# A transformer-style block with recurrent, attention, feed-forward and expert layers

A Trainium2 kernel in raw Bass, and a series of changes to it. Each change is traced through the code, then its result is given.

The sync engine streams weight tiles of 128 rows into four slots of `raw`; ScalarE and GpSimd split each tile into `whi` and `wlo`, and the tensor engine multiplies them with split activations such as `xh` and `xl` into PSUM banks. VectorE and ScalarE carry the results into `arena`, whose columns are used by several layouts in turn that start at `shared`, and at the end by `G` and the `fin_` buffers. The root-mean-square factors come from `rstd` on GpSimd, which raises a scaled sum of squares to the power held in `neghalf`. In the expert phase VectorE builds one-hot rows, the tensor engine multiplies four of them at a time into `bank[0]` or `bank[1]`, and ScalarE copies each bank into `arena` as `G`. Counting semaphores such as `lo_done`, `tile_used`, `onehot` and `g_copied0` order the engines.

## The inputs

The reference program's inputs, by name, type and shape:

~~~text
x: float32 [1, 256, 1024]
w_in: float32 [1, 1024, 3072]
w_out: float32 [1, 1024, 1024]
norm_mix: float32 [1, 1024]
norm_mlp: float32 [1, 1024]
lru_conv_w: float32 [1, 4, 256]
lru_conv_b: float32 [1, 256]
lru_wa: float32 [1, 4, 64, 64]
lru_ba: float32 [1, 256]
lru_wx: float32 [1, 4, 64, 64]
lru_bx: float32 [1, 256]
lru_lambda: float32 [1, 256]
hg_lower_bounds: float32 [1, 256]
hg_norm_w: float32 [1, 64]
lru_out_norm: float32 [1, 256]
att_out_norm: float32 [1, 512]
w_ff1: float32 [1, 1024, 4096]
w_ff2: float32 [1, 4096, 1024]
norm_final: float32 [1024]
c_2: float32 [1, 1024]
w_ada_2: float32 [1, 1024, 6144]
b_ada_2: float32 [1, 6144]
norm1_w_2: float32 [1, 1024]
w_in_2: float32 [1, 1024, 7184]
w_alpha_up_2: float32 [1, 16, 512]
b_alpha_2: float32 [1, 512]
gla_norm_w_2: float32 [1, 1024]
sgu_ln_w_2: float32 [1, 1024]
sgu_ln_b_2: float32 [1, 1024]
sgu_w_2: float32 [1, 8, 128, 128]
sgu_b_2: float32 [1, 8, 128]
w_out_2: float32 [1, 1024, 1024]
norm2_w_2: float32 [1, 1024]
peer_w_q_2: float32 [1, 1024, 2048]
peer_keys1_2: float32 [1, 128, 128]
peer_keys2_2: float32 [1, 128, 128]
peer_down_2: float32 [1, 16384, 1024]
peer_up_2: float32 [1, 16384, 1024]
final_norm_w_2: float32 [1024]
~~~

## The kernel

This version passes the check below. Parts that the changes do not touch are left out, as marked.

~~~python
import concourse.bass as bass
from concourse import mybir
from concourse.alu_op_type import AluOpType as ALU
from contextlib import ExitStack
import numpy as np
F32 = mybir.dt.float32
F32R = mybir.dt.float32r
U32 = mybir.dt.uint32
ACT = mybir.ActivationFunctionType
AX = mybir.AxisListType
P = 128
D = 1024
T = 256
TT = T // P
KC = D // P
EPS = 1e-6
LOG_TINY = float(np.log(np.float32(1e-30)))
NEXP_ROWS = 128
R = 4
N_IN_F, N_IN_M, N_WOUT, N_FFN, N_IN2_F, N_IN2_M, N_WOUT2, N_WQ, N_PEER = 16, 8, 8, 32, 8, 48, 8, 16, NEXP_ROWS
T_IN_F = 0
T_IN_M = T_IN_F + N_IN_F
T_WOUT = T_IN_M + N_IN_M
T_FFN = T_WOUT + N_WOUT
# ... lines 25 to 27 left out
T_WQ = T_WOUT2 + N_WOUT2
T_PEER = T_WQ + N_WQ
T_END = T_PEER + 2 * N_PEER
N_ADA = 48
GROUPS = ["mix_T", "in_M", "y_T", "wout", "mlp_T", "ffn", "in2_T", "m_v", "m_r", "m_ga", "m_gb",
          "m_su", "m_sv", "merged_T", "wout2", "wq_T", "peer"]
TRANSPOSES = ["mix_T", "y_T", "mlp_T", "in2_T", "merged_T", "wq_T"]
READ_OUT = {"in_M": "in_m", "wout": "x1_done", "ffn": "x2_done", "m_v": "v_out", "m_r": "r_out",
            "m_ga": "ga_out", "m_gb": "gb_out", "m_su": "su_out", "m_sv": "sv_out", "wout2": "x3_done"}
def acc_freed(group, bank):
    before = GROUPS[:GROUPS.index(group)]
    if not before or group == "peer":
        return None
    last = before[-1]
    return ("turned_xg", turn(last[:-2], 4, bank + 1)) if last in TRANSPOSES else (READ_OUT[last], bank + 1)
def acc_filled(group, bank):
    before = GROUPS[:GROUPS.index(group)]
    return sum(4 if g in TRANSPOSES else 3 for g in before) + bank + 1
COLS = {}
_at = 0
# ... lines 48 to 51 left out
NCOLS = _at
LEVELS = [1, 2, 4, 8, 16, 32, 64]
PAIRS = [(a, b) for a in range(16) for b in range(16) if (a + 1) * (b + 1) <= 16]
NPAIR = len(PAIRS)
TURNS = ["mix", "y", "mlp", "in2", "merged", "wq"]
SQUARES = ["mix", "lru", "att", "mlp", "fin", "in2", "sgv", "wq", "last"]
ROOTS = ["mix", "hg", "lru", "att", "mlp", "fin", "in2", "sgv", "gla", "wq", "last"]
def turn(name, per, n):
    return per * TURNS.index(name) + n
def squared(name, n=2):
    return 2 * SQUARES.index(name) + n
def rooted(name):
    return ROOTS.index(name) + 1
class Steps:
    def __init__(self, eng, sem):
        self.eng, self.sem, self.n = eng, sem, 0
    def __call__(self, ins):
        ins.then_inc(self.sem, 1)
        self.n += 1
        return self.n
    def sync(self):
        self.eng.wait_ge(self.sem, self.n)
def build(nc, x, stream, ada, cols, rows, lru_w, hgmask, causal, alibi, iota, walr, wup, sguw, keys, out):
    ctx = ExitStack()
    with ctx:
        def sb(name, shape, dt=F32):
            return ctx.enter_context(nc.sbuf_tensor(name, shape, dt))
        sems = {}
        def S(name):
            if name not in sems:
                sems[name] = ctx.enter_context(nc.semaphore(name))
            return sems[name]
        raw = sb("raw", [P, R, 1024])
        whi = sb("whi", [P, R, 1024], F32R)
        wlo = sb("wlo", [P, R, 1024], F32R)
        xh = sb("xh", [P, KC, T], F32R)
        xl = sb("xl", [P, KC, T], F32R)
        ua = sb("ua", [P, 2, T])
        uh = sb("uh", [P, 2, T], F32R)
        ul = sb("ul", [P, 2, T], F32R)
        xs = sb("xs", [P, TT * D])
        ident = sb("ident", [P, P])
        col = sb("col", [P, NCOLS])
        st = sb("st", [P, 64])
        mod = sb("mod", [P, 48])
        arena = sb("arena", [P, 32768])
        xres = xs[:, :].rearrange("p (a d) -> p a d", a=TT)
        i1T, i2T, gT = (xs[:, 256 * j:256 * (j + 1)] for j in range(3))
        oneA = xs[:, 768:1280].rearrange("p (r n) -> p r n", r=4)
        oneB = xs[:, 1280:1792].rearrange("p (r n) -> p r n", r=4)
        iot = xs[:, 1792:1920]
        x_spill = nc.dram_tensor("x_spill", [P, TT * D], F32, kind="Internal").ap()
        g_spill = nc.dram_tensor("g_spill", [P, D], F32, kind="Internal").ap()
        top = [0]
        def take(n, *dims):
            a = arena[:, top[0]:top[0] + n]
            top[0] += n
            assert top[0] <= 32768, top[0]
            if len(dims) == 2:
                a = a.rearrange("p (a b) -> p a b", a=dims[0])
            if len(dims) == 3:
                a = a.rearrange("p (a b c) -> p a b c", a=dims[0], b=dims[1])
            return a
        xn = take(2048, TT, D)
        xg = take(2048, KC, T)
        tmp = take(1024)
        ones = take(128)
        neghalf = st[:, 48:56]
        shared = top[0]
        zF = take(4096, 16, T)
        zM = take(2048, TT, D)
        y = take(2048, TT, D)
        adar = take(4096, R, 1024)
        lw = take(256, 4, 64)
        sil = take(8)
        c8 = take(2)
        tiny = take(16)
        xc, la, lb_, lc, ld, gy = (take(512, 2, T) for _ in range(6))
        ri = take(1024, 4, T)
        hk, hq, hb, h1, h2 = (take(512, 2, T) for _ in range(5))
        hdec = take(1024, 2, 512)
        hQ = take(1024, 2, 512)
        hK = take(1024, 2, 512)
        sg = take(512, 2, 256)
        att = take(1024, 8, P)
        attx = take(512, 4, P)
        msk = take(1024, 8, P)
        ali = take(384)
        sc, pp, pT = (t_.rearrange("p a b -> p (a b)")[:, 0:768].rearrange("p (a b) -> p a b", a=2)
                      for t_ in (hdec, hQ, hK))
        nmx, psm, prs = take(16), take(16), take(16)
        hss, hrs = take(8), take(8)
        top[0] = shared
        qk = take(2048, 8, T)
        mv, mr, mga, mgb, msu, msv = (take(2048, TT, D) for _ in range(6))
        t1, t2, t3, tG = (take(1024, 4, T) for _ in range(4))
        AT = take(1536, 12, P)
        go = take(2048, TT, D)
        rw = take(3072, 3, D)
        sgw = take(1024, 8, P)
        caus = take(128)
# ... lines 153 to 181 left out
        G = arena[:, :].rearrange("p (t n) -> p t n", t=T)
        fin_x = arena[:, 0:2048].rearrange("p (a d) -> p a d", a=TT)
        fin_t = arena[:, 2048:4096].rearrange("p (a d) -> p a d", a=TT)
        fin_g = arena[:, 4096:5120]
        fin_w = arena[:, 5120:6144]
        fin_o = arena[:, 6144:8192].rearrange("p (a d) -> p a d", a=TT)
        bank = [ctx.enter_context(nc.psum_tensor(f"bank{i}", [P, 512], F32)) for i in range(8)]
        def c_(name, j=None, n=1):
            a, b = COLS[name]
            return col[:, a:b] if j is None else col[:, a + j:a + j + n]
        def s_(k, n=2):
            return st[:, 2 * k:2 * k + n]
        SS = dict(mix=0, lru=1, att=2, mlp=3, fin=4, n1=5, sgm=6, sgv=7, n2=8, last=9, sgs=10)
        RS_AT = 12
        raw_full = [S(f"raw_full{s}") for s in range(R)]
        ada_full = [S(f"ada_full{s}") for s in range(R)]
        hi_done, lo_done, tile_used = S("hi_done"), S("lo_done"), S("tile_used")
        acc_ready = S("acc_ready")
        ada_used = S("ada_used")
        block = ctx.enter_context(nc.Block())
        @block.sync
        def _(sp):
            def tile(slot, row, free):
                if free is not None:
                    sp.wait_ge(lo_done, free)
                sp.dma_start(raw[:, slot, :], stream[bass.ds(row, P), :]).then_inc(raw_full[slot], 16)
            sp.dma_start(xs[:, :], x).then_inc(S("x_in"), 16)
            sp.dma_start(col[:, :], cols).then_inc(S("col_in"), 16)
            sp.dma_start(ident[:, :], iota[:, P:2 * P]).then_inc(S("ident_in"), 16)
            for n in range(R):
                tile(n, n * P, None)
            sp.dma_start(lw.rearrange("p a b -> p (a b)"), lru_w).then_inc(S("consts1_in"), 16)
            sp.dma_start(msk.rearrange("p a b -> p (a b)").bitcast(U32), hgmask).then_inc(S("consts1_in"), 16)
            sp.dma_start(tmp, rows[:, 0:D].to_broadcast([P, D])).then_inc(S("consts1_in"), 16)
            sp.dma_start(ali, alibi).then_inc(S("consts1_in"), 16)
            with sp.Fori(0, (T_FFN - R) // R) as i:
                for u in range(R):
                    tile(u, i * (R * P) + (R + u) * P, i * R + (u + 1))
            for n in range(R):
                sp.dma_start(adar[:, n, :], ada[n * P:(n + 1) * P, :]).then_inc(ada_full[n], 16)
            with sp.Fori(0, N_ADA // R - 1) as i:
                for u in range(R):
                    sp.wait_ge(ada_used, i * R + (u + 1))
                    sp.dma_start(adar[:, u, :], ada[bass.ds(i * (R * P) + (R + u) * P, P), :])\
                        .then_inc(ada_full[u], 16)
            with sp.Fori(0, (T_IN2_F + 8 - T_FFN) // R) as i:
                for u in range(R):
                    tile(u, i * (R * P) + (T_FFN + u) * P, i * R + (T_FFN - R + u + 1))
            sp.wait_ge(S("fin_done"), 2)
            sp.dma_start(wal.rearrange("p a b -> p (a b)"), walr).then_inc(S("consts2_in"), 16)
            sp.dma_start(wupt, wup).then_inc(S("consts2_in"), 16)
            sp.dma_start(rw.rearrange("p a b -> p (a b)"), rows[:, D:4 * D].to_broadcast([P, 3 * D]))\
                .then_inc(S("consts2_in"), 16)
            sp.dma_start(sgw.rearrange("p a b -> p (a b)"), sguw).then_inc(S("consts2_in"), 16)
            sp.dma_start(caus, causal).then_inc(S("consts2_in"), 16)
            with sp.Fori(0, (T_WQ - T_IN2_F) // R) as i:
                for u in range(R):
                    tile(u, i * (R * P) + (T_IN2_F + 8 + u) * P, i * R + (T_IN2_F + 8 - R + u + 1))
            sp.wait_ge(S("unturned"), turn("wq", 2, 2))
            sp.dma_start(x_spill, xs[:, :]).then_inc(S("spilled"), 16)
            sp.wait_ge(S("gates_done"), 4)
            sp.dma_start(g_spill, gate2).then_inc(S("spilled"), 16)
            sp.wait_ge(S("spilled"), 32)
            sp.dma_start(iot, iota[:, 0:P]).then_inc(S("iota_in"), 16)
            sp.wait_ge(S("turned_lo"), turn("wq", 4, 4))
            sp.dma_start(ky.rearrange("p a b -> p (a b)"), keys).then_inc(S("keys_in"), 16)
            with sp.Fori(0, (T_END - T_WQ - 8) // R) as i:
                for u in range(R):
                    tile(u, i * (R * P) + (T_WQ + 8 + u) * P, i * R + (T_WQ + 8 - R + u + 1))
            sp.wait_ge(S("peer_gated"), N_PEER)
            sp.dma_start(fin_x.rearrange("p a d -> p (a d)"), x_spill).then_inc(S("last_in"), 16)
            sp.dma_start(fin_g, g_spill).then_inc(S("last_in"), 16)
            sp.dma_start(fin_w, rows[:, 4 * D:5 * D].to_broadcast([P, D])).then_inc(S("last_in"), 16)
            for tt in range(TT):
                sp.wait_ge(S("out_done"), tt + 1)
                sp.dma_start(out[tt * P:(tt + 1) * P, :], fin_o[:, tt, :]).then_inc(S("stored"), 16)
            sp.wait_ge(S("stored"), 16 * TT)
        @block.gpsimd
        def _(pool):
            def lo(slot, count):
                pool.wait_ge(hi_done, count)
                nc.gpsimd.tensor_tensor(wlo[:, slot, :], raw[:, slot, :], whi[:, slot, :].bitcast(F32),
                                        ALU.subtract).then_inc(lo_done, 1)
            def los(a, b):
                with pool.Fori(0, (b - a) // R) as i:
                    for u in range(R):
                        lo((a + u) % R, i * R + (a + u + 1))
            own = Steps(pool, S("pool_steps"))
            def rstd(sem, count, src, dst, n, scale, done):
                pool.wait_ge(sem, count)
                own(nc.gpsimd.tensor_scalar(dst, src, scale, EPS, ALU.mult, ALU.add))
                own.sync()
                nc.gpsimd.tensor_tensor(dst, dst, neghalf[:, 0:n], ALU.pow).then_inc(done, 1)
            def rs(name):
                return st[:, 2 * (RS_AT + SS[name]):2 * (RS_AT + SS[name]) + 2]
            own(nc.gpsimd.memset(neghalf, -0.5))
            nc.gpsimd.memset(ones, 1.0).then_inc(S("ones_set"), 1)
            own.sync()
            rstd(S("squares"), squared("mix"), s_(SS["mix"]), rs("mix"), 2, 1.0 / D, S("roots"))
            for n in range(R):
                lo(n, n + 1)
            los(R, T_WOUT + R)
            rstd(S("hg_ss"), 1, hss, hrs, 8, 1.0 / 64, S("roots"))
            rstd(S("squares"), squared("lru"), s_(SS["lru"]), rs("lru"), 2, 1.0 / 256, S("roots"))
            rstd(S("squares"), squared("att"), s_(SS["att"]), rs("att"), 2, 1.0 / 512, S("roots"))
            los(T_WOUT + R, T_FFN + R)
            rstd(S("squares"), squared("mlp"), s_(SS["mlp"]), rs("mlp"), 2, 1.0 / D, S("roots"))
# ... lines 289 to 299 left out
        def _(act):
            def hi(slot, group, used):
                act.wait_ge(raw_full[slot], group * 16 + 16)
                if used is not None:
                    act.wait_ge(tile_used, used)
                nc.scalar.activation(whi[:, slot, :], raw[:, slot, :], ACT.Copy).then_inc(hi_done, 1)
            def his(a, b):
                with act.Fori(0, (b - a) // R) as i:
                    for u in range(R):
                        hi((a + u) % R, i + (a + u) // R, i * R + (a + u + 1 - R))
            own = Steps(act, S("act_steps"))
            def sums(src, tt, n, scratch, dst, done):
                nc.scalar.activation(scratch[:, tt, 0:n], src, ACT.Square, accum_out=dst[:, tt:tt + 1])\
                    .then_inc(done, 1)
            def upper(name):
                for b in range(4):
                    act.wait_ge(S("turned_xg"), turn(name, 4, b + 1))
                    nc.scalar.activation(xh[:, 2 * b:2 * b + 2, :], xg[:, 2 * b:2 * b + 2, :], ACT.Copy)\
                        .then_inc(S("turned_hi"), 1)
            act.wait_ge(S("x_in"), 16)
# ... lines 320 to 329 left out
            act.wait_ge(S("in_f"), 16)
            nc.scalar.activation(hk, zF[:, 6:8, :], ACT.Sigmoid, scale=-1.0).then_inc(S("hk_done"), 1)
            nc.scalar.activation(hq, zF[:, 4:6, :], ACT.Sigmoid).then_inc(S("hq_sig"), 1)
            act.wait_ge(S("in_m"), 4)
            nc.scalar.activation(sg, zM[:, :, 256:512], ACT.Sigmoid).then_inc(S("sg_sig"), 1)
            act.wait_ge(S("gy_arg"), 1)
            nc.scalar.activation(ld, gy, ACT.Sigmoid, scale=2.0 * 0.7978845608028654).then_inc(S("gy_sig"), 1)
# ... lines 337 to 379 left out
            his(T_WOUT + R, T_FFN + R)
            act.wait_ge(S("x1_done"), 4)
            for tt in range(TT):
                sums(xres[:, tt, :], tt, D, xn, s_(SS["mlp"]), S("squares"))
            upper("mlp")
            def unit(slot, used, freed, func, done):
                act.wait_ge(tile_used, used)
                if freed is not None:
                    act.wait_ge(S(done + "_lo"), freed)
                nc.scalar.activation(ua[:, slot, :], bank[4 + slot][:, 0:T], func).then_inc(S(done + "_act"), 1)
            def units(base, count, func, name, ahead):
                def his_of(i, n0):
                    for n in (base + 3 + n0 * 2, base + 4 + n0 * 2):
                        if ahead or n < T_END:
                            hi(n % R, i + n // R if i is not None else n // R,
                               i * R + (n + 1 - R) if i is not None else n + 1 - R)
# ... lines 396 to 433 left out
            def read_out(group, tiles_end, dst, func, sum_to=None):
                for b in range(4):
                    if b < 3:
                        act.wait_ge(acc_ready, acc_filled(group, b))
                    else:
                        act.wait_ge(tile_used, tiles_end)
                    extra = {} if sum_to is None else dict(accum_out=sum_to[:, b:b + 1])
                    last = nc.scalar.activation(dst[:, b // 2, (b % 2) * 512:(b % 2 + 1) * 512], bank[b][:, :],
                                                func, **extra)
                    last.then_inc(S(READ_OUT[group]), 1)
# ... lines 444 to 471 left out
            with act.Fori(0, T // 8) as i:
                for b in range(2):
                    act.wait_ge(S("onehot_used"), i * 8 + (4 * b + 4))
                    nc.scalar.activation(arena[:, bass.ds(i * 1024 + 512 * b, 512)], bank[b][:, :], ACT.Copy)\
                        .then_inc(S(f"g_copied{b}"), 1)
            units(T_PEER, N_PEER, ACT.Gelu, "peer", False)
            act.wait_ge(S("x4_done"), 4)
            for tt in range(TT):
                sums(fin_x[:, tt, :], tt, D, fin_o, s_(SS["last"]), S("squares"))
        @block.tensor
        def _(pe):
            def f_tile(slot, count, dst):
                pe.wait_ge(lo_done, count)
                for k in range(KC):
                    h_, l_ = whi[:, slot, k * P:(k + 1) * P], wlo[:, slot, k * P:(k + 1) * P]
                    nc.tensor.matmul(dst, h_, xh[:, k, :], start=(k == 0), stop=False)
                    nc.tensor.matmul(dst, h_, xl[:, k, :], start=False, stop=False)
                    last = nc.tensor.matmul(dst, l_, xh[:, k, :], start=False, stop=(k == KC - 1))
                last.then_inc(tile_used, 1)
            def m_tile(slot, count, ah, al, group=None, final=False):
                pe.wait_ge(lo_done, count)
                for b in range(4):
                    tt, half = b // 2, b % 2
# ... lines 495 to 506 left out
            def m_group(a, group):
                for k in range(KC):
                    m_tile((a + k) % R, a + k + 1, xh[:, k, :], xl[:, k, :], group if k == 0 else None, k == KC - 1)
            def transposes(group, name, src):
                pe.wait_ge(S("unturned"), turn(name, 2, 2))
                for b in range(4):
                    freed = acc_freed(group, b)
                    if freed:
                        pe.wait_ge(S(freed[0]), freed[1])
                    for j in range(2):
                        for tt in range(TT):
                            k = 2 * b + j
                            last = nc.tensor.transpose(bank[b][:, j * T + tt * P:j * T + (tt + 1) * P],
                                                       src[:, tt, k * P:(k + 1) * P], ident[:, :])
                    last.then_inc(acc_ready, 1)
            pe.wait_ge(S("ident_in"), 16)
            transposes("mix_T", "mix", xn)
            pe.wait_ge(S("turned_lo"), turn("mix", 4, 4))
            for n in range(2):
                f_tile(n, n + 1, bank[4 + n][:, 0:T])
# ... lines 527 to 543 left out
            def ada_tiles(a, b):
                with pe.Fori(a // R, b // R) as i:
                    for u in range(R):
                        pe.wait_ge(ada_full[u], i * 16 + 16)
                        for k in range(KC):
                            last = nc.tensor.matmul(bank[3][:, bass.ds(i * R + u, 1)],
                                                    adar[:, u, k * P:(k + 1) * P], sil[:, k:k + 1],
                                                    start=(k == 0), stop=(k == KC - 1))
                        last.then_inc(ada_used, 1)
            pe.wait_ge(S("in_m"), 4)
            pe.wait_ge(S("sil_done"), 1)
            ada_tiles(0, 16)
# ... lines 556 to 593 left out
            def a_scores(h):
                ps = slice(64 * (h % 2), 64 * (h % 2) + 64)
                if h >= 2:
                    pe.wait_ge(S("a_max"), h - 1)
                q_, k_ = zF[ps, 8 + h // 2, :], zF[ps, 12 + h // 2, :]
                nc.tensor.matmul(bank[6 + h % 2][:, 0:128], q_[:, 0:P], k_[:, 0:P], start=True, stop=True)
                nc.tensor.matmul(bank[6 + h % 2][:, 128:384], q_[:, P:T], k_, start=True, stop=True)\
                    .then_inc(S("a_sc"), 1)
# ... lines 602 to 604 left out
            for h in range(8):
# ... lines 606 to 618 left out
                nc.tensor.matmul(bank[1][:, o_], pT[:, h % 2, 128:256], zM[:, 0, v_], start=True, stop=False)
                nc.tensor.matmul(bank[1][:, o_], pT[:, h % 2, 256:384], zM[:, 1, v_], start=False, stop=True)\
                    .then_inc(S("a_o"), 1)
            pe.wait_ge(S("lru_h"), 1)
# ... lines 623 to 630 left out
            transposes("y_T", "y", y)
            pe.wait_ge(S("turned_lo"), turn("y", 4, 4))
            m_group(T_WOUT, "wout")
            transposes("mlp_T", "mlp", xn)
            pe.wait_ge(S("turned_lo"), turn("mlp", 4, 4))
            def pairs(base, count, group, name):
                def m_of(slot, count_, u, ready, **kw):
                    pe.wait_ge(S(name + "_lo"), ready)
                    m_tile(slot, count_, uh[:, u, :], ul[:, u, :], **kw)
                f_tile(base % R, base + 1, bank[4][:, 0:T])
                f_tile((base + 1) % R, base + 2, bank[5][:, 0:T])
                m_of((base + 2) % R, base + 3, 0, 1, group=group)
                with pe.Fori(0, (count - 2) // 2) as j:
                    for u in range(2):
                        pe.wait_ge(S(name + "_act"), j * 2 + (1 + u))
                        f_tile((base + 3 + 2 * u) % R, j * 4 + (base + 4 + 2 * u), bank[4 + u][:, 0:T])
                        m_of((base + 4 + 2 * u) % R, j * 4 + (base + 5 + 2 * u), (1 + u) % 2, j * 2 + (2 + u))
                n = base + 2 * count - 1
                m_of(n % R, n + 1, (count - 1) % 2, count, final=True)
            pairs(T_FFN, N_FFN, "ffn", "ffn")
            transposes("in2_T", "in2", xn)
            pe.wait_ge(S("turned_lo"), turn("in2", 4, 4))
            for n in range(2):
                f_tile((T_IN2_F + n) % R, T_IN2_F + n + 1, bank[4 + n][:, 0:T])
# ... lines 655 to 665 left out
            for h in range(4):
                last = nc.tensor.matmul(bank[6 + h // 2][:, (h % 2) * T:(h % 2 + 1) * T], wupt[:, h * P:(h + 1) * P],
                                        alT, start=True, stop=True)
            last.then_inc(S("z_mm"), 1)
            m_group(T_IN2_M + 8, "m_r")
            for g in range(2):
# ... lines 672 to 674 left out
                for k in range(KC):
                    last = nc.tensor.matmul(bank[4 + k // 4][:, (k % 4) * P:(k % 4 + 1) * P], ones, dg[:, k * P:(k + 1) * P],
                                            start=True, stop=True)
                    if k % 4 == 3:
                        last.then_inc(S("gate_mm"), 1)
# ... lines 680 to 682 left out
            for tt in range(TT):
                for h in range(4):
                    last = nc.tensor.matmul(bank[4 + tt][:, h * P:(h + 1) * P], t3[:, h, tt * P:(tt + 1) * P],
                                            t2[:, h, tt * P:(tt + 1) * P], start=True, stop=True)
                last.then_inc(S("g_sc"), 1)
            for h in range(4):
                last = nc.tensor.matmul(bank[6][:, h * P:(h + 1) * P], t1[:, h, 0:P], t1[:, h, P:T],
                                        start=True, stop=True)
            last.then_inc(S("g_sc"), 1)
            m_group(T_IN2_M + 24, "m_gb")
# ... lines 693 to 695 left out
            for tt in range(TT):
                for h in range(4):
                    dst = bank[4 + 2 * tt + h // 2][:, (h % 2) * T:(h % 2 + 1) * T]
                    last = nc.tensor.matmul(dst, AT[:, 4 * tt + h, :], mv[:, tt, h * T:(h + 1) * T],
                                            start=True, stop=(tt == 0))
                    if tt:
                        last = nc.tensor.matmul(dst, AT[:, 8 + h, :], mv[:, 0, h * T:(h + 1) * T],
                                                start=False, stop=True)
            last.then_inc(S("gla_o"), 1)
            pe.wait_ge(S("sgw_masked"), 1)
            pe.wait_ge(S("sv_done"), 2)
            pe.wait_ge(S("o_out"), 8)
            for tt in range(TT):
                for g in range(8):
                    last = nc.tensor.matmul(bank[4 + 2 * tt + g // 4][:, (g % 4) * P:(g % 4 + 1) * P], sgw[:, g, :],
                                            msv[:, tt, g * P:(g + 1) * P], start=True, stop=True)
                    if g % 4 == 3:
                        last.then_inc(S("sgu_mm"), 1)
            transposes("merged_T", "merged", go)
            pe.wait_ge(S("turned_lo"), turn("merged", 4, 4))
            m_group(T_WOUT2, "wout2")
            transposes("wq_T", "wq", xn)
            pe.wait_ge(S("turned_lo"), turn("wq", 4, 4))
            for n in range(2):
                f_tile((T_WQ + n) % R, T_WQ + n + 1, bank[4 + n][:, 0:T])
            for n in range(2, R):
                pe.wait_ge(S("pq_out"), n - 1)
                f_tile((T_WQ + n) % R, T_WQ + n + 1, bank[4 + n % 2][:, 0:T])
            with pe.Fori(0, N_WQ // R - 1) as i:
                for u in range(R):
                    pe.wait_ge(S("pq_out"), i * R + (R + u - 1))
                    f_tile(u, i * R + (T_WQ + R + u + 1), bank[4 + u % 2][:, 0:T])
            pe.wait_ge(S("keys_in"), 16)
            pe.wait_ge(S("pq_out"), 16)
            for q in range(8):
                if q >= 4:
                    pe.wait_ge(S("sc_out"), q - 3)
                for j in range(4):
                    n = 4 * q + j
                    tt, m = n // 16, n % 16
                    last = nc.tensor.matmul(bank[q % 4][:, j * P:(j + 1) * P], pq[:, m, tt * P:(tt + 1) * P],
                                            ky[:, m % 2, :], start=True, stop=True)
                last.then_inc(S("sc_mm"), 1)
            pe.wait_ge(S("chosen"), 1)
            for j, src in enumerate((t1f, t2f, tg)):
                for tt in range(TT):
                    last = nc.tensor.transpose(bank[4 + j // 2][:, (j % 2) * T + tt * P:(j % 2) * T + (tt + 1) * P],
                                               src[:, 8 * tt:8 * tt + 8, :], ident[:, :])
            last.then_inc(S("chosen_T"), 1)
            with pe.Fori(0, T // 8) as i:
                for b in range(2):
                    if b:
                        pe.wait_ge(S("g_copied1"), i)
                    else:
                        pe.wait_ge(S("g_copied0"), i)
                    for j in range(4):
                        pe.wait_ge(S("onehot"), i * 8 + (4 * b + j + 1))
                        nc.tensor.matmul(bank[b][:, j * P:(j + 1) * P], oneB[:, j, :], oneA[:, j, :],
                                         start=True, stop=True).then_inc(S("onehot_used"), 1)
            pe.wait_ge(S("g_copied1"), T // 8)
            pairs(T_PEER, N_PEER, "peer", "peer")
        @block.vector
        def _(v):
            own = Steps(v, S("dve_steps"))
            tst, tsc, ttt, stt = nc.vector.tensor_tensor, nc.vector.tensor_scalar, nc.vector.tensor_tensor, \
                nc.vector.scalar_tensor_tensor
            def rs(name, tt):
                a = 2 * (RS_AT + SS[name]) + tt
                return st[:, a:a + 1]
            def scaled(name, key):
                v.wait_ge(S("roots"), rooted(name))
                for tt in range(TT):
                    tsc(xn[:, tt, :], xres[:, tt, :], rs(key, tt), None, ALU.mult).then_inc(S("unturned"), 1)
            def turned(group, name, gains, shifts=None):
                for b in range(4):
                    v.wait_ge(acc_ready, acc_filled(group, b))
                    for j in range(2):
                        k = 2 * b + j
                        src = bank[b][:, j * T:(j + 1) * T]
                        if gains is None:
                            ins = nc.vector.tensor_copy(xg[:, k, :], src)
                        elif shifts is None:
                            ins = tsc(xg[:, k, :], src, gains[:, k:k + 1], None, ALU.mult)
                        else:
                            ins = tsc(xg[:, k, :], src, gains[:, k:k + 1], shifts[:, k:k + 1], ALU.mult, ALU.add)
                        if j:
                            ins.then_inc(S("turned_xg"), 1)
                for b in range(4):
                    v.wait_ge(S("turned_hi"), turn(name, 4, b + 1))
                    last = ttt(xl[:, 2 * b:2 * b + 2, :], xg[:, 2 * b:2 * b + 2, :],
                               xh[:, 2 * b:2 * b + 2, :].bitcast(F32), ALU.subtract)
                    last.then_inc(S("turned_lo"), 1)
            def filled(group, b, tiles_end):
                if b < 3:
                    v.wait_ge(acc_ready, acc_filled(group, b))
                else:
                    v.wait_ge(tile_used, tiles_end)
            v.wait_ge(S("col_in"), 16)
# ... lines 794 to 812 left out
            def chunks(a, n, dst, j0, done, scale=None):
                with v.Fori(0, n // 2) as i:
                    for u in range(2):
                        v.wait_ge(tile_used, i * 2 + (a + u + 1))
                        d_ = dst[:, bass.ds(i * 2 + (j0 + u), 1), :]
                        src = bank[4 + u][:, 0:T].unsqueeze(1)
                        if scale is None:
                            nc.vector.tensor_copy(d_, src).then_inc(done, 1)
                        else:
                            tsc(d_, src, scale, None, ALU.mult).then_inc(done, 1)
            chunks(T_IN_F, 8, zF, 0, S("in_f"))
            chunks(T_IN_F + 8, 4, zF, 8, S("in_f"), 0.125)
            chunks(T_IN_F + 12, 4, zF, 12, S("in_f"))
            for b in range(4):
                filled("in_M", b, T_WOUT)
                nc.vector.tensor_copy(zM[:, b // 2, (b % 2) * 512:(b % 2 + 1) * 512], bank[b][:, :])\
                    .then_inc(S("in_m"), 1)
            v.wait_ge(S("in_f"), 16)
            for c in range(2):
                own(tsc(xc[:, c, :], zF[:, c, :], c_("convw", 4 * c + 3), c_("convb", c), ALU.mult, ALU.add))
            for j in (2, 1, 0):
                own.sync()
                for c in range(2):
                    last = stt(xc[:, c, 3 - j:T], zF[:, c, 0:T - 3 + j], c_("convw", 4 * c + j),
                               xc[:, c, 3 - j:T], ALU.mult, ALU.add)
                    if j:
                        own(last)
            last.then_inc(S("xc_done"), 1)
            own(ttt(gy, zF[:, 2:4, :], zF[:, 2:4, :], ALU.mult)); own.sync()
            own(tsc(gy, gy, 0.044715, 1.0, ALU.mult, ALU.add)); own.sync()
            ttt(gy, gy, zF[:, 2:4, :], ALU.mult).then_inc(S("gy_arg"), 1)
            f_ = zF[:, 6:8, :]
            stt(h1, f_, -1.0, f_, ALU.mult, ALU.max).then_inc(S("hf_abs"), 1)
            v.wait_ge(S("hq_sig"), 1)
            own(ttt(hq, hq, zF[:, 4:6, :], ALU.mult))
            v.wait_ge(S("sg_sig"), 1)
            own(ttt(sg, sg, zM[:, :, 256:512], ALU.mult))
            v.wait_ge(S("gy_sig"), 1)
            own(ttt(gy, zF[:, 2:4, :], ld, ALU.mult))
            v.wait_ge(S("hf_ln"), 1)
            own(stt(h1, f_, 0.0, h1, ALU.min, ALU.subtract)); own.sync()
# ... lines 854 to 869 left out
            def level_diff(l):
                h = LEVELS[l]
                if l >= 2:
                    v.wait_ge(S("h_qk"), l)
                g_ = bf.rearrange("p (a n) -> p a n", n=2 * h)
                ttt(hdec[:, l % 2, :].rearrange("p (a n) -> p a n", n=2 * h), g_,
                    g_[:, :, h - 1:h].to_broadcast([P, 256 // h, 2 * h]), ALU.subtract).then_inc(S("h_diff"), 1)
            def level_qk(l):
                h = LEVELS[l]
                v.wait_ge(S("h_dec"), l + 1)
                if l >= 2:
                    v.wait_ge(S("h_sc"), 2 * l)
                sh = "p (a two h) -> p a two h"
                d_, k_, q_, K_, Q_ = (t_.rearrange(sh, two=2, h=h) for t_ in
                                      (hdec[:, l % 2, :], kf, qf, hK[:, l % 2, :], hQ[:, l % 2, :]))
                ttt(K_[:, :, 0, :], k_[:, :, 0, :], d_[:, :, 0, :], ALU.mult)
                ttt(Q_[:, :, 1, :], q_[:, :, 1, :], d_[:, :, 1, :], ALU.mult).then_inc(S("h_qk"), 1)
# ... lines 887 to 941 left out
            def a_soft(h):
                v.wait_ge(S("a_sc"), h + 1)
                if h >= 2:
                    v.wait_ge(S("a_exp"), h - 1)
                own(stt(sc[:, h % 2, :], ali, 2.0 ** -(h + 1), bank[6 + h % 2][:, 0:384], ALU.mult, ALU.add))
                own.sync()
                for tt, (a, b) in enumerate(((0, 128), (128, 384))):
                    own(nc.vector.tensor_reduce(nmx[:, 2 * h + tt:2 * h + tt + 1], sc[:, h % 2, a:b], AX.X, ALU.max))
                own.sync()
                tsc(nmx[:, 2 * h:2 * h + 2], nmx[:, 2 * h:2 * h + 2], -1.0, None, ALU.mult).then_inc(S("a_max"), 1)
# ... lines 952 to 976 left out
            v.wait_ge(ada_used, N_ADA)
            ttt(mod[:, :], bank[3][:, 0:48], c_("bada"), ALU.add).then_inc(S("mod_done"), 1)
            v.wait_ge(S("roots"), rooted("lru"))
            v.wait_ge(S("roots"), rooted("att"))
            for tt in range(TT):
                own(tsc(y[:, tt, 0:256], y[:, tt, 0:256], rs("lru", tt), None, ALU.mult))
            for tt in range(TT):
                tsc(y[:, tt, 512:1024], y[:, tt, 512:1024], rs("att", tt), None, ALU.mult).then_inc(S("unturned"), 1)
            turned("y_T", "y", c_("ygain"))
            def add_to_x(group, tiles_end, done):
                for b in range(4):
                    filled(group, b, tiles_end)
                    xv = xres[:, b // 2, (b % 2) * 512:(b % 2 + 1) * 512]
                    ttt(xv, xv, bank[b][:, :], ALU.add).then_inc(S(done), 1)
# ... lines 991 to 993 left out
            def split_units(slot, name, n, used):
                v.wait_ge(S(name + "_gated"), n)
                if used is not None:
                    v.wait_ge(tile_used, used)
                nc.vector.tensor_copy(uh[:, slot, :], ua[:, slot, :]).then_inc(S(name + "_uh"), 1)
                v.wait_ge(S(name + "_uh"), n)
                ttt(ul[:, slot, :], ua[:, slot, :], uh[:, slot, :].bitcast(F32), ALU.subtract)\
                    .then_inc(S(name + "_lo"), 1)
            def hidden(base, count, name, gate):
                for i in range(2):
                    v.wait_ge(S(name + "_act"), i + 1)
                    gate(i, i).then_inc(S(name + "_gated"), 1)
                    split_units(i, name, i + 1, None)
                with v.Fori(0, (count - 2) // 2) as j:
                    for u in range(2):
                        v.wait_ge(S(name + "_act"), j * 2 + (3 + u))
                        gate(u, j * 2 + (2 + u)).then_inc(S(name + "_gated"), 1)
                        split_units(u, name, j * 2 + (3 + u), j * 4 + (base + 3 + 2 * u))
# ... lines 1012 to 1031 left out
            def read_out(group, tiles_end, dst, done):
                for b in range(4):
                    filled(group, b, tiles_end)
                    nc.vector.tensor_copy(dst[:, b // 2, (b % 2) * 512:(b % 2 + 1) * 512], bank[b][:, :])\
                        .then_inc(S(done), 1)
# ... lines 1037 to 1104 left out
            for tt in range(TT):
# ... lines 1106 to 1111 left out
                own.sync()
                ttt(go[:, tt, :], go[:, tt, :], msu[:, tt, :], ALU.add).then_inc(S("unturned"), 1)
            turned("merged_T", "merged", None)
            for b in range(4):
# ... lines 1116 to 1128 left out
            LOWEST = -3.0e38
# ... lines 1130 to 1189 left out
            def onehots(t, j, used):
                if used is not None:
                    v.wait_ge(S("onehot_used"), used)
                nc.vector.tensor_scalar(oneB[:, j, :], iot, i2T[:, bass.ds(t, 1)], None, ALU.is_equal)
                nc.vector.tensor_scalar(oneA[:, j, :], iot, i1T[:, bass.ds(t, 1)], gT[:, bass.ds(t, 1)],
                                        ALU.is_equal, ALU.mult).then_inc(S("onehot"), 1)
            for j in range(4):
                onehots(j, j, None)
# ... lines 1198 to 1205 left out
            for b in range(4):
# ... lines 1207 to 1209 left out
                ttt(fin_x[:, b // 2, cs], fin_x[:, b // 2, cs], fin_t[:, b // 2, cs], ALU.add)\
                    .then_inc(S("x4_done"), 1)
            v.wait_ge(S("roots"), rooted("last"))
            v.wait_ge(S("last_in"), 48)
# ... lines 1214 to 1216 left out
def f_tiles(w):
    n = w.shape[1] // P
    return w.reshape(KC, P, n, P).transpose(2, 1, 0, 3).reshape(n, P, D)
def columns(v_):
    return v_.reshape(-1, P).T
def interleave(f, m):
    order = [f[0]]
    for i in range(len(f) - 1):
        order += [f[i + 1], m[i]]
    return order + [m[len(m) - 1]]
def kernel(**inputs):
# ... lines 1228 to 1277 left out
    for name, v_ in arrays.items():
        arrays[name] = v_ = np.ascontiguousarray(v_)
        args[name] = nc.dram_tensor(name, v_.shape, mybir.dt.from_np(v_.dtype), kind="ExternalInput").ap()
    args["out"] = nc.dram_tensor("out", (T, D), F32, kind="ExternalOutput").ap()
# ... lines 1282 to 1285 left out
~~~

## The check

Each version is built for the chip and then run in the instruction-level simulator with its race detector on. The run must end, and the outputs must be finite and agree with the reference within bounds. A version can fail by a data race (a PSUM bank conflict among them), a semaphore race, a deadlock, NaN or inf, wrong values, a read of memory that it has not written, or a refusal by the build. The simulator fills memory that was never written with NaN and refuses most reads of bytes that still belong to an earlier tile.

## Change 1, to the kernel above

~~~diff
--- before.py
+++ after.py
@@ -742,16 +742,18 @@
                     last = nc.tensor.transpose(bank[4 + j // 2][:, (j % 2) * T + tt * P:(j % 2) * T + (tt + 1) * P],
                                                src[:, 8 * tt:8 * tt + 8, :], ident[:, :])
             last.then_inc(S("chosen_T"), 1)
-            with pe.Fori(0, T // 8) as i:
+            def weights4(b, count, copied):
+                if copied is not None:
+                    pe.wait_ge(S(f"g_copied{b}"), copied)
+                for j in range(4):
+                    pe.wait_ge(S("onehot"), count + (j + 1))
+                    nc.tensor.matmul(bank[b][:, j * P:(j + 1) * P], oneB[:, j, :], oneA[:, j, :],
+                                     start=True, stop=True).then_inc(S("onehot_used"), 1)
+            for b in range(2):
+                weights4(b, 4 * b, None)
+            with pe.Fori(0, T // 8 - 1) as i:
                 for b in range(2):
-                    if b:
-                        pe.wait_ge(S("g_copied1"), i)
-                    else:
-                        pe.wait_ge(S("g_copied0"), i)
-                    for j in range(4):
-                        pe.wait_ge(S("onehot"), i * 8 + (4 * b + j + 1))
-                        nc.tensor.matmul(bank[b][:, j * P:(j + 1) * P], oneB[:, j, :], oneA[:, j, :],
-                                         start=True, stop=True).then_inc(S("onehot_used"), 1)
+                    weights4(b, i * 8 + (8 + 4 * b), i + 1)
             pe.wait_ge(S("g_copied1"), T // 8)
             pairs(T_PEER, N_PEER, "peer", "peer")
         @block.vector
~~~

The change moves the one-hot matmuls into a helper `weights4`, takes the first round out of the tensor engine's loop without a wait on `g_copied0` or `g_copied1`, and runs one loop iteration fewer. Two things are to be checked: whether `bank[0]` and `bank[1]` are free when the first round writes them, and whether the `onehot` and `g_copied` counts inside the loop match the rounds they guard.

With `i` equal to 0 the replaced waits ask `g_copied0` and `g_copied1` for 0, a count that a semaphore holds before any increment. Passing `None` to `weights4` therefore removes no order. `bank[0]` and `bank[1]` last took scores at q = 4 and 5. `pe.wait_ge(S("chosen"), 1)` still stands between those matmuls and the one-hots, the transposes behind it write only `bank[4]` and `bank[5]`, and the first one-hot matmul still waits for `onehot` at 1. The first round has no earlier round's copy to wait for.

Trip i of the shortened loop is round i + 1. Its `count` is 8(i + 1) + 4b, so matmul j waits for `onehot` at 8(i + 1) + 4b + j + 1, the number of its own one-hot pair. The wait for `g_copied{b}` at i + 1 means that ScalarE has copied round i out of that bank.

One round and `T // 8 - 1` = 31 trips give 256 matmuls. ScalarE's last wait is `onehot_used` at 31·8 + 8 = 256, and its 32 copies of `bank[1]` bring `g_copied1` to the 32 asked for before `pairs`.

Verdict: it passes the check.

Result: the version passed the check.

## Change 2, to the kernel above

This one passes the check and is taken as given; a later change starts from it.

~~~diff
--- before.py
+++ after.py
@@ -219,6 +219,9 @@
                     tile(u, i * (R * P) + (R + u) * P, i * R + (u + 1))
             for n in range(R):
                 sp.dma_start(adar[:, n, :], ada[n * P:(n + 1) * P, :]).then_inc(ada_full[n], 16)
+            sp.wait_ge(S("in_m"),4)
+            nc.sync.dma_start(nc.dram_tensor("d_zF",[P,4096],F32,kind="Internal").ap(), zF.rearrange("p a b -> p (a b)")).then_inc(S("dbgs"),16)
+            nc.sync.dma_start(nc.dram_tensor("d_zM",[P,2048],F32,kind="Internal").ap(), zM.rearrange("p a b -> p (a b)")).then_inc(S("dbgs"),16)
             with sp.Fori(0, N_ADA // R - 1) as i:
                 for u in range(R):
                     sp.wait_ge(ada_used, i * R + (u + 1))
@@ -237,6 +240,8 @@
             with sp.Fori(0, (T_WQ - T_IN2_F) // R) as i:
                 for u in range(R):
                     tile(u, i * (R * P) + (T_IN2_F + 8 + u) * P, i * R + (T_IN2_F + 8 - R + u + 1))
+            nc.sync.dma_start(nc.dram_tensor("d_go",[P,2048],F32,kind="Internal").ap(), go.rearrange("p a b -> p (a b)")).then_inc(S("dbgs"),16)
+            nc.sync.dma_start(nc.dram_tensor("d_msu",[P,2048],F32,kind="Internal").ap(), msu.rearrange("p a b -> p (a b)")).then_inc(S("dbgs"),16)
             sp.wait_ge(S("unturned"), turn("wq", 2, 2))
             sp.dma_start(x_spill, xs[:, :]).then_inc(S("spilled"), 16)
             sp.wait_ge(S("gates_done"), 4)
~~~

## Change 3, on top of change 2

~~~diff
--- before.py
+++ after.py
@@ -116,7 +116,7 @@
         xg = take(2048, KC, T)
         tmp = take(1024)
         ones = take(128)
-        neghalf = st[:, 48:56]
+        neghalf = take(16)
         shared = top[0]
         zF = take(4096, 16, T)
         zM = take(2048, TT, D)
@@ -227,10 +227,17 @@
                     sp.wait_ge(ada_used, i * R + (u + 1))
                     sp.dma_start(adar[:, u, :], ada[bass.ds(i * (R * P) + (R + u) * P, P), :])\
                         .then_inc(ada_full[u], 16)
+            sp.wait_ge(S("unturned"), turn("y", 2, 2))
+            nc.sync.dma_start(nc.dram_tensor("d_y",[P,2048],F32,kind="Internal").ap(), y.rearrange("p a b -> p (a b)")).then_inc(S("dbgs"),16)
+            nc.sync.dma_start(nc.dram_tensor("d_mod",[P,48],F32,kind="Internal").ap(), mod[:, :]).then_inc(S("dbgs"),16)
+            sp.wait_ge(S("dbgs"), 64)
+            sp.wait_ge(S("x1_done"),4)
+            nc.sync.dma_start(nc.dram_tensor("d_xa",[P,2048],F32,kind="Internal").ap(), xs[:, :]).then_inc(S("dbgs"),16)
             with sp.Fori(0, (T_IN2_F + 8 - T_FFN) // R) as i:
                 for u in range(R):
                     tile(u, i * (R * P) + (T_FFN + u) * P, i * R + (T_FFN - R + u + 1))
             sp.wait_ge(S("fin_done"), 2)
+            nc.sync.dma_start(nc.dram_tensor("d_x1",[P,2048],F32,kind="Internal").ap(), xs[:, :]).then_inc(S("dbgs"),16)
             sp.dma_start(wal.rearrange("p a b -> p (a b)"), walr).then_inc(S("consts2_in"), 16)
             sp.dma_start(wupt, wup).then_inc(S("consts2_in"), 16)
             sp.dma_start(rw.rearrange("p a b -> p (a b)"), rows[:, D:4 * D].to_broadcast([P, 3 * D]))\
~~~

The change moves `neghalf` from `st` to sixteen columns of `arena` and adds DMAs that copy `y`, `mod` and, twice, `xs` to DRAM, with new waits on the sync engine. Two things are to be checked: whether `neghalf` still holds -0.5 at every `rstd` call, the one for `last` included, and whether both reads of `xs` are ordered before the next write of `xs`.

`xn`, `xg`, `tmp` and `ones` end at column 5248, so `neghalf` becomes columns 5248 to 5264 of `arena`. GpSimd's `memset(neghalf, -0.5)` stands at the head of its program. Trip 5, b = 0 of ScalarE's copy loop writes columns 5120 to 5632, which puts `G` of token 41 over those sixteen. Later `fin_w`, `arena[:, 5120:6144]`, is loaded from `rows` over them too.

The `rstd` for `last` needs `squares` at 18, whose last two increments ScalarE makes behind `x4_done`, after the whole `G` loop. Its `ALU.pow` with `neghalf[:, 0:n]` takes its exponent from columns that hold routing weights or `fin_w`, not -0.5. `roots` still reaches 11, so VectorE goes on with a false factor and `out` is wrong.

The reads of `xs` hold. `d_xa` follows `x1_done` at 4 and `d_x1` follows `fin_done` at 2; the tiles of ffn and wout2, the groups that `READ_OUT` pairs with `x2_done` and `x3_done`, are issued behind them on the same queue over the same 16 engines, and a later descriptor's completion there means the earlier reads are finished.

Verdict: it gives wrong values.

Result: the version gave wrong values.

~~~text
output 0 (1, 256, 1024): relative error 6.148e+08 (under 2e-2 is asked for); farthest at (0, 55, 130): -53505224704.0 for -15.556341171264648
~~~

## Change 4, to the kernel above

~~~diff
--- before.py
+++ after.py
@@ -116,7 +116,7 @@
         xg = take(2048, KC, T)
         tmp = take(1024)
         ones = take(128)
-        neghalf = st[:, 48:56]
+        neghalf = take(16)
         shared = top[0]
         zF = take(4096, 16, T)
         zM = take(2048, TT, D)
~~~

The change takes `neghalf`, the exponent operand of `rstd`, from sixteen columns of `arena` in place of columns 48 to 56 of `st`, which moves `shared` up by sixteen. Two things are to be checked: whether `neghalf` still holds -0.5 at every `rstd` call after `G` and `fin_w` are written, and whether every layout that starts at `shared` still fits in `arena`.

`take` hands out columns in order: `xn` to 2048, `xg` to 4096, `tmp` to 5120, `ones` to 5248, then `neghalf` to 5264. GpSimd sets these to -0.5 at the head of its program. `G` is `arena[:, :]`, and ScalarE fills it 512 columns at a time from `i * 1024 + 512 * b`; at i = 5, b = 0 that is 5120 to 5632, so token 41's weights replace the constant. The sync engine then loads `fin_w` into `arena[:, 5120:6144]`, again across those columns.

Both tenants come after the early `rstd` calls, but the one for `last` waits for `squares` at 18, and ScalarE raises the last two only after its `G` loop and `x4_done`. It raises the mean square to a routing weight or a `fin_w` entry where an inverse square root is meant. VectorE's wait for `roots` at 11 is met all the same, so it receives the false factor, and `out` leaves with wrong values.

The layouts are not what breaks. The first adds 25818 columns and ends at 31082, the second reaches 31504 at `caus`, and `take` asserts the 32768 limit at every call.

Verdict: it gives wrong values.

Result: the version gave wrong values.

~~~text
output 0 (1, 256, 1024): relative error 6.148e+08 (under 2e-2 is asked for); farthest at (0, 55, 130): -53505224704.0 for -15.556342124938965
~~~
